# Padded and offset placement of the high/low split operands and weight buffers, with small SBUF tiles merged to pay for the space

A Trainium2 kernel in Tile, reviewed for correctness before it was run.

## The reference

~~~python
import math
import jax, jax.numpy as jnp
from jax import lax
import numpy as np
D_MODEL = 2048
BATCH = 1
SEQ = 256
DEPTH = 1
DEC_BATCH = 8
DEC_SEQ = 8
PAST_LEN = 2048
PAGE_SIZE = 128
D_A = D_MODEL // 2
CHUNK = 128
SGU_GROUPS = 8
SGU_HEAD = D_A // SGU_GROUPS
D_B = D_MODEL // 2
CONV_WIDTH = 31
N_MEM = 256
N_MEM_HEADS = 4
D_C = D_MODEL // 2
MEM_HEAD_DIM = D_C // N_MEM_HEADS
N_BRANCH = 3
D_FF = 4 * D_MODEL
N_IN = 2 * D_A + 2 * D_B + D_C + N_BRANCH * D_MODEL
SPLITS = [D_A, 2 * D_A, 2 * D_A + D_B, 2 * D_A + 2 * D_B, 2 * D_A + 2 * D_B + D_C]
EPS = 1e-6
kernel_name = "gated_parallel_sgu_conformer_memattn_decoder_step"
def rms_norm(x, g):
    xf = x.astype(jnp.float32)
    y = xf * lax.rsqrt(jnp.mean(xf * xf, axis=-1, keepdims=True) + EPS)
    return (y * g.astype(jnp.float32)).astype(x.dtype)
def layer_norm(x, g, b):
    xf = x.astype(jnp.float32)
    mu = jnp.mean(xf, axis=-1, keepdims=True)
    xc = xf - mu
    y = xc * lax.rsqrt(jnp.mean(xc * xc, axis=-1, keepdims=True) + EPS)
    return (y * g.astype(jnp.float32) + b.astype(jnp.float32)).astype(x.dtype)
def mem_kv(mem, mem_norm_g, w_mem_kv):
    b = mem.shape[0]
    kv = rms_norm(mem, mem_norm_g) @ w_mem_kv
    k, v = jnp.split(kv, 2, axis=-1)
    return (k.reshape(b, N_MEM, N_MEM_HEADS, MEM_HEAD_DIM),
            v.reshape(b, N_MEM, N_MEM_HEADS, MEM_HEAD_DIM))
def causal_dwconv(c_ext, conv_w, conv_b):
    out = lax.conv_general_dilated(
        c_ext, conv_w[:, None, :].astype(c_ext.dtype), window_strides=(1,), padding='VALID',
        dimension_numbers=('NWC', 'WIO', 'NWC'), feature_group_count=D_B)
    return out + conv_b
def layer(x, mem_k, mem_v, conv_hist,
          attn_norm_g, w_in, b_gate, sgu_ln_g, sgu_ln_b, sgu_w, sgu_b, w_a_out,
          conv_w, conv_b, conv_ln_g, conv_ln_b, w_b_out, w_c_out, w_o,
          mlp_norm_g, w_up, w_down):
    bsz, s, _ = x.shape
    h = rms_norm(x, attn_norm_g)
    z = h @ w_in
    u, v, glu_a, glu_b, q, gates = jnp.split(z, SPLITS, axis=-1)
    u = jax.nn.gelu(u)
    v = layer_norm(jax.nn.gelu(v), sgu_ln_g, sgu_ln_b)
    n = min(s, CHUNK)
    vc = v.reshape(bsz, s // n, n, SGU_GROUPS, SGU_HEAD)
    w_s = sgu_w[:, :n, :n] * jnp.tril(jnp.ones((n, n), dtype=sgu_w.dtype))
    mixed = jnp.einsum('gts,bcsgh->bctgh', w_s, vc) + sgu_b[:, :n].T[None, None, :, :, None]
    y_a = (u * mixed.reshape(bsz, s, D_A)) @ w_a_out
    c = glu_a * jax.nn.sigmoid(glu_b)
    c_ext = jnp.concatenate([conv_hist.astype(c.dtype), c], axis=1)
    dc = causal_dwconv(c_ext, conv_w, conv_b)
    y_b = jax.nn.silu(layer_norm(dc, conv_ln_g, conv_ln_b)) @ w_b_out
    new_hist = c_ext[:, -(CONV_WIDTH - 1):]
    qh = q.reshape(bsz, s, N_MEM_HEADS, MEM_HEAD_DIM)
    scores = jnp.einsum('bshd,bmhd->bhsm', qh, mem_k).astype(jnp.float32) / math.sqrt(MEM_HEAD_DIM)
    probs = jax.nn.softmax(scores, axis=-1).astype(mem_v.dtype)
    o = jnp.einsum('bhsm,bmhd->bshd', probs, mem_v).reshape(bsz, s, D_C)
    y_c = o @ w_c_out
    g = jax.nn.sigmoid(gates + b_gate).reshape(bsz, s, N_BRANCH, D_MODEL)
    merged = g[:, :, 0] * y_a + g[:, :, 1] * y_b + g[:, :, 2] * y_c
    x = x + merged @ w_o
    h2 = rms_norm(x, mlp_norm_g)
    x = x + jnp.square(jax.nn.relu(h2 @ w_up)) @ w_down
    return x, new_hist, v
def setup_inputs(seed: int = 0) -> dict:
    key = jax.random.key(seed)
    ks = jax.random.split(key, 32)
    f32 = jnp.float32
    def nrm(k, shape, scale):
        return jax.random.normal(k, shape, f32) * scale
    return {
        "x_prompt": nrm(ks[0], (BATCH, SEQ, D_MODEL), 1.0),
        "x_sample": nrm(ks[1], (DEC_BATCH, DEC_SEQ, D_MODEL), 1.0),
        "mem_prompt": nrm(ks[2], (BATCH, N_MEM, D_MODEL), 1.0),
        "cache_mem_k": nrm(ks[3], (DEPTH, DEC_BATCH, N_MEM, N_MEM_HEADS, MEM_HEAD_DIM), 1.0),
        "cache_mem_v": nrm(ks[4], (DEPTH, DEC_BATCH, N_MEM, N_MEM_HEADS, MEM_HEAD_DIM), 1.0),
        "state_conv": nrm(ks[5], (DEPTH, DEC_BATCH, CONV_WIDTH - 1, D_B), 0.5),
        "attn_norm_g": 1.0 + nrm(ks[6], (DEPTH, D_MODEL), 0.02),
        "w_in": nrm(ks[7], (DEPTH, D_MODEL, N_IN), D_MODEL ** -0.5),
        "b_gate": nrm(ks[8], (DEPTH, N_BRANCH * D_MODEL), 0.02),
        "sgu_ln_g": 1.0 + nrm(ks[9], (DEPTH, D_A), 0.02),
        "sgu_ln_b": nrm(ks[10], (DEPTH, D_A), 0.02),
        "sgu_w": nrm(ks[11], (DEPTH, SGU_GROUPS, CHUNK, CHUNK), CHUNK ** -0.5),
        "sgu_b": 1.0 + nrm(ks[12], (DEPTH, SGU_GROUPS, CHUNK), 0.1),
        "w_a_out": nrm(ks[13], (DEPTH, D_A, D_MODEL), D_A ** -0.5),
        "conv_w": nrm(ks[14], (DEPTH, CONV_WIDTH, D_B), CONV_WIDTH ** -0.5),
        "conv_b": nrm(ks[15], (DEPTH, D_B), 0.02),
        "conv_ln_g": 1.0 + nrm(ks[16], (DEPTH, D_B), 0.02),
        "conv_ln_b": nrm(ks[17], (DEPTH, D_B), 0.02),
        "w_b_out": nrm(ks[18], (DEPTH, D_B, D_MODEL), D_B ** -0.5),
        "mem_norm_g": 1.0 + nrm(ks[19], (DEPTH, D_MODEL), 0.02),
        "w_mem_kv": nrm(ks[20], (DEPTH, D_MODEL, 2 * D_C), D_MODEL ** -0.5),
        "w_c_out": nrm(ks[21], (DEPTH, D_C, D_MODEL), D_C ** -0.5),
        "w_o": nrm(ks[22], (DEPTH, D_MODEL, D_MODEL), D_MODEL ** -0.5),
        "mlp_norm_g": 1.0 + nrm(ks[23], (DEPTH, D_MODEL), 0.02),
        "w_up": nrm(ks[24], (DEPTH, D_MODEL, D_FF), D_MODEL ** -0.5),
        "w_down": nrm(ks[25], (DEPTH, D_FF, D_MODEL), D_FF ** -0.5),
        "final_norm_g": 1.0 + nrm(ks[26], (D_MODEL,), 0.02),
    }
def reference(x_prompt, x_sample, mem_prompt, cache_mem_k, cache_mem_v, state_conv,
              attn_norm_g, w_in, b_gate, sgu_ln_g, sgu_ln_b, sgu_w, sgu_b, w_a_out,
              conv_w, conv_b, conv_ln_g, conv_ln_b, w_b_out, mem_norm_g, w_mem_kv,
              w_c_out, w_o, mlp_norm_g, w_up, w_down, final_norm_g):
    xp, xs = x_prompt, x_sample
    mk_p, mv_p, hist_p, hist_s, chunk_v_s = [], [], [], [], []
    for l in range(DEPTH):
        lw = (attn_norm_g[l], w_in[l], b_gate[l], sgu_ln_g[l], sgu_ln_b[l], sgu_w[l], sgu_b[l],
              w_a_out[l], conv_w[l], conv_b[l], conv_ln_g[l], conv_ln_b[l], w_b_out[l],
              w_c_out[l], w_o[l], mlp_norm_g[l], w_up[l], w_down[l])
        k_p, v_p = mem_kv(mem_prompt, mem_norm_g[l], w_mem_kv[l])
        zero_hist = jnp.zeros((xp.shape[0], CONV_WIDTH - 1, D_B), xp.dtype)
        xp, hp, _ = layer(xp, k_p, v_p, zero_hist, *lw)
        xs, hs, vs = layer(xs, cache_mem_k[l], cache_mem_v[l], state_conv[l], *lw)
        mk_p.append(k_p)
        mv_p.append(v_p)
        hist_p.append(hp)
        hist_s.append(hs)
        chunk_v_s.append(vs)
    y_prompt = rms_norm(xp, final_norm_g)
    y_sample = rms_norm(xs, final_norm_g)
    new_mem_k_prompt = jnp.stack(mk_p, axis=0)
    new_mem_v_prompt = jnp.stack(mv_p, axis=0)
    new_conv_state_prompt = jnp.stack(hist_p, axis=0)
    new_conv_state_sample = jnp.stack(hist_s, axis=0)
    new_chunk_v_sample = jnp.stack(chunk_v_s, axis=0)
    return (y_prompt, y_sample, new_mem_k_prompt, new_mem_v_prompt,
            new_conv_state_prompt, new_conv_state_sample, new_chunk_v_sample)
_first_inputs = setup_inputs
def setup_inputs(seed=0):
    import zlib
    import numpy as np
    out = dict(_first_inputs(seed))
    spreads = {}
    factors = {'b_gate': 8.0,
     'sgu_ln_g': 8.101,
     'sgu_ln_b': 8.314,
     'conv_b': 4.237,
     'conv_ln_g': 7.497,
     'conv_ln_b': 8.0,
     'mem_norm_g': 8.462,
     'mlp_norm_g': 3.375,
     'final_norm_g': 8.342,
     'cache_mem_k': 3.377,
     'cache_mem_v': 2.689,
     'sgu_b': 4.321}
    for name, (base, spread) in spreads.items():
        noise = np.random.default_rng([zlib.crc32(name.encode()), seed]).standard_normal(out[name].shape)
        drawn = base * np.exp(spread * noise) if base else spread * noise
        out[name] = __import__('jax').numpy.asarray(drawn.astype(out[name].dtype))
    for name, factor in factors.items():
        out[name] = (out[name] * factor).astype(out[name].dtype)
    return out
_narrow_inputs = setup_inputs
def setup_inputs(seed=0):
    out = dict(_narrow_inputs(seed))
    wider = {'sgu_ln_g': 3.2,
     'sgu_ln_b': 3.2,
     'conv_ln_g': 3.41,
     'conv_ln_b': 3.21,
     'final_norm_g': 3.25}
    for name, times in wider.items():
        mean = out[name].mean()
        out[name] = (mean + times * (out[name] - mean)).astype(out[name].dtype)
    return out
_drawn_inputs = setup_inputs
def setup_inputs(seed=0):
    import zlib
    import numpy as np
    out = dict(_drawn_inputs(seed))
    spreads = {}
    factors = {}
    for name, (base, spread) in spreads.items():
        noise = np.random.default_rng([zlib.crc32(name.encode()), seed]).standard_normal(out[name].shape)
        drawn = base * np.exp(spread * noise) if base else spread * noise
        out[name] = __import__('jax').numpy.asarray(drawn.astype(out[name].dtype))
    for name, factor in factors.items():
        out[name] = (out[name] * factor).astype(out[name].dtype)
    return out
~~~

## The kernel before

This version passed the check below.

Parts that the change does not touch are left out, as marked.

~~~python
from collections import defaultdict
from contextlib import ExitStack
import concourse.bass as bass
import concourse.tile as tile
from concourse import mybir
from concourse.masks import make_identity
from concourse._compat import with_exitstack
F32 = mybir.dt.float32
F32R = mybir.dt.float32r
AF = mybir.ActivationFunctionType
ALU = mybir.AluOpType
AX = mybir.AxisListType
D = 2048
NP, NS, NT = 256, 64, 320
DEPTH_LOAD = 4
RAW_BUFS = 3
DEPTH_SPLIT = 2
EPS = 1e-6
CONV_PACE = 0.75
WARM = 5
class PacedVector:
    HALF = ("tensor_scalar", "tensor_copy")
    def __init__(self, engine):
        self.engine = engine
# ... lines 25 to 42 left out
):
    nc = tc.nc
    V = PacedVector(nc.vector)
    pool = ctx.enter_context(tc.tile_pool(name="sb", bufs=1))
    psum = ctx.enter_context(tc.tile_pool(name="ps", bufs=1, space=bass.MemoryType.PSUM))
    counter = [0]
    def sb(shape, tag, dt=F32, bufs=1, name=None):
        counter[0] += 1
        return pool.tile(shape, dt, tag=tag, name=f"{name or tag}_{counter[0]}", bufs=bufs)
    def ps_main(shape):
        counter[0] += 1
        return psum.tile(shape, F32, tag="main", name=f"acc_{counter[0]}", bufs=6)
    def ps_misc(shape):
        counter[0] += 1
        return psum.tile(shape, F32, tag="misc", name=f"misc_{counter[0]}", bufs=2)
    def tmp():
        return sb([128, NT], "tr", bufs=3)
    def f32(ap):
        return ap.bitcast(F32)
    def split(hi, lo, src):
        nc.scalar.activation(hi, src, AF.Copy)
        V.tensor_tensor(out=lo, in0=src, in1=f32(hi), op=ALU.subtract)
    def split_scaled(hi, lo, src, g):
        nc.scalar.activation(hi, src, AF.Copy, scale=g)
        V.scalar_tensor_tensor(
            out=lo, in0=src, scalar=g, in1=f32(hi), op0=ALU.mult, op1=ALU.subtract
        )
    delayed = []
    clock = [0]
    def after(n, fn):
        delayed.append((clock[0] + n, fn))
    def run_delayed():
        clock[0] += 1
# ... lines 76 to 79 left out
    def newton(r, v, t):
        V.tensor_tensor(out=t, in0=r, in1=r, op=ALU.mult)
        V.tensor_tensor(out=t, in0=t, in1=v, op=ALU.mult)
        V.tensor_scalar(t, t, -0.5, 1.5, op0=ALU.mult, op1=ALU.add)
        V.tensor_tensor(out=r, in0=r, in1=t, op=ALU.mult)
    def flush():
        while delayed:
            delayed.pop(0)[1]()
    def rstd_chain(v, r, t, sums, scale, then=None, gap=1, between=()):
        V.tensor_scalar(v, sums, scale, EPS, op0=ALU.mult, op1=ALU.add)
        def root():
            nc.scalar.activation(r, v, AF.Sqrt)
# ... lines 92 to 104 left out
    def rstd_row(v, sums, scale):
        r = sb([128, NT], "rstd")
        rstd_chain(v, r, tmp, sums, scale)
        return r
# ... lines 109 to 147 left out
    for g in groups:
        first[g["key"]] = len(halves)
        for h in range(g["nk"] // 2):
            halves.append((g, h))
    NH = len(halves)
    ends = [h == g["nk"] // 2 - 1 and g["kind"] == "T" for g, h in halves]
    raws, parts = {}, {}
    issued = [0, 0, 0]
    def pieces(j):
        return (slice(0, 1), slice(1, 2)) if j == 0 else (slice(0, 2),)
    def load_to(i):
        while issued[0] <= min(i, NH - 1):
# ... lines 160 to 164 left out
            for ks in pieces(j):
                nc.sync.dma_start(t[:, ks], src[:, ks])
            raws[j] = t
            issued[0] += 1
    def split_part(j, k):
        g, h = halves[j]
        hi, t = parts[j][:2]
        nc.scalar.activation(hi[:, k], t[:, k], AF.Copy, scale=col("attn_g", 2 * h + k))
    def residue_part(j, k):
        g, h = halves[j]
        hi, t, lo = parts[j]
        V.scalar_tensor_tensor(
            out=lo[:, k], in0=t[:, k], scalar=col("attn_g", 2 * h + k),
            in1=f32(hi[:, k]), op0=ALU.mult, op1=ALU.subtract,
        )
    def split_alloc(j):
        hi = sb([128, 2, 512], "whi", F32R, bufs=3, name="whi")
        parts[j] = [hi, raws.pop(j)]
    def residue_alloc(j):
        parts[j].append(sb([128, 2, 512], "wlo", F32R, bufs=3, name="wlo"))
    def split_to(i):
        while issued[1] <= min(i, NH - 1):
            j = issued[1]
            issued[1] += 1
            split_alloc(j)
            if halves[j][0]["src"] is win:
                for k in range(2):
                    split_part(j, k)
            else:
                nc.scalar.activation(parts[j][0], parts[j][1], AF.Copy)
    def residue_to(i):
        while issued[2] <= min(i, NH - 1):
# ... lines 197 to 202 left out
            else:
                hi, t, lo = parts[j]
                V.tensor_tensor(out=lo, in0=t, in1=f32(hi), op=ALU.subtract)
    side = defaultdict(list)
    def spread(lo, hi, steps):
        slots = [i for i in range(lo, hi) if not ends[i]] or [lo]
        for s, fn in enumerate(steps):
            side[slots[s * len(slots) // len(steps)]].append(fn)
    def later(at, fn):
        side[at].append(fn)
    S = {}
    def prologue():
# ... lines 215 to 218 left out
        xn = sb([128, 2, D], "T1", name="xn")
        xs = sb([64, D], "T2", name="xs")
        xp_v = x_prompt[0].rearrange("(t p) d -> p t d", p=128)
        xs_v = x_sample.rearrange("b s d -> (b s) d")
# ... lines 223 to 226 left out
        S["x_load"] = x_load
        for j, (c0, w) in enumerate(((0, 256), (256, 256), (512, 512))):
            x_load(c0, w)
            load_to(j)
        S["ones"] = sb([128, 128], "ones")
        V.memset(S["ones"], 1.0 / 1024)
        wp = ps_misc([128, 512])
        for _ in range(WARM):
            nc.tensor.matmul(wp[:, :128], S["ones"], S["ones"], start=True, stop=True)
        warm = sb([128, 1], "warm")
        nc.scalar.activation(warm, S["ones"][:, 0:1], AF.Copy)
        S["xss"] = sb([128, 3, 4], "xss")
        V.memset(S["xss"], 1.0)
        ident = sb([128, 128], "ident")
        make_identity(nc, ident)
        S["ident"] = ident
        r0 = 0
        S["col"] = {"attn_g": 104}
        for name, src, n in (
            ("mlp_g", mlp_g, 16), ("mem_g", mem_g, 16), ("b_gate", b_gate, 48),
            ("conv_b", conv_b, 8), ("conv_ln_g", conv_ln_g, 8), ("conv_ln_b", conv_ln_b, 8),
        ):
            nc.gpsimd.dma_start(rest[r0:r0 + n, :], src[0].rearrange("(r c) -> r c", c=128))
            S["col"][name] = r0
            r0 += n
        vecs = sb([128, 120], "vecs")
        S["vecs"] = vecs
        vp = ps_misc([128, 512])
        nc.tensor.transpose(vp[:, :16], ag, ident[:16, :16])
        V.tensor_copy(vecs[:, 104:120], vp[:, :16])
        S["hh"] = sb([128, 16, NT], "HH", F32R, name="hh")
        S["hl"] = sb([128, 16, NT], "HL", F32R, name="hl")
        S["toks"] = [(xn[:, 0], 128, 0), (xn[:, 1], 128, 128), (xs, 64, 256)]
        split_alloc(0)
        residue_alloc(0)
        issued[1] = issued[2] = 1
        for k in range(2):
            x_in_step(k)
            split_part(0, k)
            residue_part(0, k)
        load_to(3)
        S["x_load"](1024, 512)
    def x_in_step(m):
        pt = ps_misc([128, 512])
        for a, p, c0 in S["toks"]:
            nc.tensor.transpose(
                pt[:, c0:c0 + p], a[:, 128 * m:128 * (m + 1)], S["ident"][:p, :p]
            )
        split(S["hh"][:, m], S["hl"][:, m], pt[:, :NT])
    def early_steps():
        ident = S["ident"]
        ss = {}
        def vec_step():
            vp = ps_misc([128, 512])
            nc.tensor.transpose(vp[:, :104], S["rest"], ident[:104, :104])
            nc.scalar.activation(S["vecs"][:, :104], vp[:, :104], AF.Copy)
            mask = sb([128, 4], "rowmask")
            V.tensor_reduce(
                mask, ident.rearrange("p (h b s) -> p b h s", h=4, b=4), axis=AX.XY, op=ALU.add
            )
            S["mask"] = mask
        def sq_step(c, i):
            a, p, c0 = S["toks"][i]
            d = sb([128, 512], "at", bufs=3)
            nc.scalar.activation(
                d[:p], a[:, 512 * c:512 * (c + 1)], AF.Square, accum_out=S["xss"][:p, i, c:c + 1]
            )
        def rstd_step():
            tot = sb([128, 3], "xst3")
            V.tensor_reduce(tot, S["xss"], axis=AX.X, op=ALU.add)
            ss["r"] = rstd_col(tot, 1.0 / D, 3, spread_step)
        def spread_step():
            for i, (a, p, c0) in enumerate(S["toks"]):
                b = ss[i] = sb([128, 128], "at", bufs=3)
                V.tensor_copy(b[:p], ss["r"][:p, i:i + 1].to_broadcast([p, 128]))
        def row_step():
            pr = ps_misc([128, 512])
            for i, (a, p, c0) in enumerate(S["toks"]):
                nc.tensor.matmul(pr[:, c0:c0 + p], ss[i][:p], ident[:p, :p], start=True, stop=True)
            S["rstd1"] = sb([128, NT], "rstd1")
            nc.scalar.activation(S["rstd1"], pr[:, :NT], AF.Copy)
# ... lines 308 to 314 left out
    def conv_setup():
        ident = S["ident"]
        cx = [sb([128, 4, 590], "T3a", name="cx0"), sb([128, 4, 590], "T3b", name="cx1")]
        S["cx"] = cx
        S["dc"] = sb([128, 8, NT], "T6", name="dc")
        hist = sb([120, 2, 1024], "T4a", name="hist")
        cwn = sb([31, 1024], "T4b", name="cwn")
        for g in range(2):
            nc.sync.dma_start(
                hist[:, g], state_conv[0, 4 * g:4 * g + 4].rearrange("b t c -> (b t) c")
            )
        nc.sync.dma_start(cwn, conv_w[0])
        nc.sync.dma_start(out_hist_s[0, :, 0:14, :], state_conv[0, :, 8:22, :])
        for t in cx:
            nc.gpsimd.memset(t[:, :, 0:30], 0.0)
        cw = sb([128, 8, 31], "cw")
        S["cw"] = cw
        steps = []
        def cw_step():
            p = ps_misc([128, 8, 64])
            for ct in range(8):
                nc.tensor.transpose(
                    p[:, ct, :31], cwn[:, 128 * ct:128 * (ct + 1)], ident[:31, :31]
                )
            nc.scalar.activation(cw, p[:, :, :31], AF.Copy)
        steps.append(cw_step)
        def hist_step(ct):
            p = ps_misc([128, 2, 256])
# ... lines 343 to 352 left out
        for ct in range(8):
            steps.append(lambda ct=ct: hist_step(ct))
        return steps
    def cx_of(ct):
        return S["cx"][ct // 4][:, ct % 4]
    def conv_step(ct, w):
        c = cx_of(ct)
        cs = c[:, 286:590].rearrange("p (b w) -> p b w", w=38)
        o = S["dc"][:, ct, 0:NP]
        os_ = S["dc"][:, ct, NP:NT].rearrange("p (b s) -> p b s", s=8)
        wc = S["cw"][:, ct, w:w + 1]
        for out, src in ((o, c[:, w:w + NP]), (os_, cs[:, :, w:w + 8])):
            if w == 0:
                V.tensor_scalar(out, src, wc, col("conv_b", ct), op0=ALU.mult, op1=ALU.add)
            else:
                V.scalar_tensor_tensor(
                    out=out, in0=src, scalar=wc, in1=out, op0=ALU.mult, op1=ALU.add
                )
    def conv_state_steps():
# ... lines 372 to 400 left out
    def conv_ln_steps():
# ... lines 402 to 404 left out
        def sum_step(c0, c1):
            if c0 == 1:
                st["acc"] = sb([128, NT], "lnacc", name="lnacc")
                V.tensor_tensor(out=st["acc"], in0=dc[:, 0], in1=dc[:, 1], op=ALU.add)
                c0 = 2
            for c in range(c0, c1):
                V.tensor_tensor(out=st["acc"], in0=st["acc"], in1=dc[:, c], op=ALU.add)
        steps.append(lambda: sum_step(1, 4))
        steps.append(lambda: sum_step(4, 8))
        def mean_step():
            st["m"] = ps_misc([128, 512])
# ... lines 416 to 422 left out
        def sq_step(c0, c1):
            for c in range(c0, c1):
                if c == 0:
                    nc.scalar.activation(st["acc"], dc[:, 0], AF.Square)
                else:
                    t = tmp()
                    nc.scalar.activation(t, dc[:, c], AF.Square)
                    V.tensor_tensor(out=st["acc"], in0=st["acc"], in1=t, op=ALU.add)
        for c in range(0, 8, 2):
            steps.append(lambda c=c: sq_step(c, c + 2))
        def var_step():
            v = ps_misc([128, 512])
            nc.tensor.matmul(v[:, :NT], S["ones"], st["acc"], start=True, stop=True)
            st["r"] = rstd_row(st["acc"], v[:, :NT], 1.0)
        steps.append(var_step)
        return steps, st
    def silu_step(c, st):
# ... lines 440 to 442 left out
        g, b = col("conv_ln_g", c), col("conv_ln_b", c)
        V.tensor_tensor(out=z, in0=z, in1=st["r"], op=ALU.mult)
        after(1, lambda: nc.scalar.activation(sg, z, AF.Sigmoid, bias=b, scale=g))
        def scale():
            V.tensor_scalar(z, z, g, b, op0=ALU.mult, op1=ALU.add)
            V.tensor_tensor(out=z, in0=z, in1=sg, op=ALU.mult)
        after(2, scale)
    def yb_step(c):
        if c == 0:
            S["yb"] = [sb([128, 8, NT], t, F32R, name="yb") for t in ("T4a", "T4b")]
        split(S["yb"][0][:, c], S["yb"][1][:, c], S["dc"][:, c])
    def sgu_setup():
        ident = S["ident"]
        reg = sb([128, 2560], "T4b", name="sgureg")
        wn = reg[:, 0:1024].rearrange("p (g s) -> p g s", g=8)
        wT = reg[:, 1024:2048].rearrange("p (g t) -> p g t", g=8)
        bd = reg[:, 2048:2560].rearrange("p (g t) -> p g t", g=8)
        S["wT"], S["bd"] = wT, bd
        nc.gpsimd.dma_start(wn, sgu_w[0].rearrange("g t s -> t g s"))
# ... lines 462 to 473 left out
        def bd_step():
            for b in range(8):
                nc.gpsimd.dma_start(
                    bd[64 + 8 * b:72 + 8 * b, :, 8 * b:8 * b + 8], wT[0:8, :, 0:8]
                )
            lngb = sb([128, 2, 1024], "T5", name="lngb")
            nc.gpsimd.dma_start(lngb[:, 0], sgu_ln_g[0].partition_broadcast(128))
            nc.gpsimd.dma_start(lngb[:, 1], sgu_ln_b[0].partition_broadcast(128))
            S["lngb"] = lngb
        steps.append(bd_step)
        return steps
    def vnat_alloc():
        v01 = sb([128, 2, 1024], "T7", name="vnat01")
        v2b = sb([128, 2, 1024], "T4a", name="vnat2")
        S["vnat"] = (v01[:, 0], v01[:, 1], v2b[:, 0])
        S["sgub"] = v2b[:, 1].rearrange("p (g t) -> p g t", g=8)
# ... lines 490 to 492 left out
    TOKW = (0, 128, 192)
# ... lines 494 to 497 left out
        nc.scalar.activation(
            S["vnat"][tt][:, 512 * n:512 * (n + 1)], p.rearrange("p a b -> p (a b)"), AF.Copy
        )
    def v_ln_steps():
        vn = S["vnat"]
        st = {}
        def stats(tt):
            if tt == 0:
                st["mv"] = sb([128, 3, 2], "bnmv")
            bs = sb([128, 2, 6], "bnst", bufs=2)
            for i in range(2):
                V.bn_stats(bs[:, i], vn[tt][:, 512 * i:512 * (i + 1)])
            V.bn_aggr(st["mv"][:, tt], bs)
        def rstd():
            st["r"] = rstd_col(st["mv"][:, :, 1], 1.0, 3)
        def scale(tt, half):
            if tt == 0 and half == 0:
                flush()
            cs = slice(512 * half, 512 * (half + 1))
# ... lines 517 to 521 left out
            V.scalar_tensor_tensor(
                out=v, in0=v, scalar=st["r"][:, tt:tt + 1], in1=S["lngb"][:, 1, cs],
                op0=ALU.mult, op1=ALU.add,
            )
            if tt == 2 and half == 1:
# ... lines 527 to 529 left out
        return (
            [lambda t=t: stats(t) for t in range(3)] + [rstd]
            + [lambda t=t, h=h: scale(t, h) for h in range(2) for t in range(3)]
        )
    def mix_step(g):
# ... lines 535 to 541 left out
        nc.tensor.matmul(
            p[:, NP:NT], vn[2][64:128, cs], S["bd"][64:128, g], start=True, stop=True
        )
        t = tmp()
        def finish():
            V.tensor_tensor(
                out=t[:, 0:NP].rearrange("p (c t) -> p c t", c=2),
                in0=p[:, 0:NP].rearrange("p (c t) -> p c t", c=2),
                in1=sgub[:, g:g + 1, :].to_broadcast([128, 2, 128]), op=ALU.add,
            )
            V.tensor_tensor(
                out=t[:, NP:NT].rearrange("p (b s) -> p b s", b=8),
                in0=p[:, NP:NT].rearrange("p (b s) -> p b s", b=8),
                in1=sgub[:, g:g + 1, 0:8].to_broadcast([128, 8, 8]), op=ALU.add,
            )
            V.tensor_tensor(out=u, in0=u, in1=t, op=ALU.mult)
        after(1, finish)
    def ya_step(g):
        if g == 0:
            flush()
            S["ya"] = sb([128, 2, 8, NT], "T2", F32R, name="ya")
        split(S["ya"][:, 0, g], S["ya"][:, 1, g], S["u"][:, g])
    def mem_load(i):
        if i == 0:
            S["mem"] = [None, None]
            S["mss"] = sb([128, 2, 2], "mss")
        t = sb([128, 2, 1024], ("T7", "T4a")[i], name="mem")
        nc.sync.dma_start(
            t, mem_prompt[0, :, 1024 * i:1024 * (i + 1)].rearrange("(t p) d -> p t d", p=128)
        )
        S["mem"][i] = t
    def mem_sq_step(i, t):
        for c in range(2):
            d = sb([128, 512], "at", bufs=3)
            src = S["mem"][i][:, t, 512 * c:512 * (c + 1)]
            acc = sb([128, 1], "ss", bufs=3)
            nc.scalar.activation(d, src, AF.Square, accum_out=acc)
            tot = S["mss"][:, 0, t:t + 1]
            if i == 0 and c == 0:
                V.tensor_copy(tot, acc)
            else:
                V.tensor_tensor(out=tot, in0=tot, in1=acc, op=ALU.add)
        if i == 1 and t == 1:
            S["mrstd"] = sb([128, 2], "mrstd")
            r = rstd_col(
                S["mss"][:, 0], 1.0 / D, 2, lambda: V.tensor_copy(S["mrstd"], r)
            )
    def mem_tr_step(k):
        if k == 0:
            S["mh"] = sb([128, 16, 256], "T1", F32R, name="mh")
            S["ml"] = sb([128, 16, 256], "T2", F32R, name="ml")
        p = ps_misc([128, 2, 256])
        for t in range(2):
# ... lines 595 to 599 left out
    def kT_step(n, t, kn):
        if n == 0 and t == 0:
            S["kT"] = sb([128, 8, 256], "T7", name="kT")
        p = ps_misc([128, 4, 128])
        for j in range(4):
            nc.tensor.transpose(p[:, j], kn[:, 128 * j:128 * (j + 1)], S["ident"])
        nc.scalar.activation(S["kT"][:, 4 * n:4 * n + 4, 128 * t:128 * (t + 1)], p, AF.Copy)
    def attn_prompt_steps(h):
        st = {}
        kt = (2 * h, 2 * h + 1)
        def scores():
            if h == 0:
                S["ob"] = sb([128, 2, 8, NT], "T2", F32R, name="ob")
            st["sc"] = ps_misc([128, 2, 256])
            for t in range(2):
                for j in range(2):
                    nc.tensor.matmul(
                        st["sc"][:, t], S["q"][:, kt[j], 128 * t:128 * (t + 1)],
                        S["kT"][:, kt[j]], start=(j == 0), stop=(j == 1),
                    )
            after(1, peak)
            after(2, soft)
            after(3, scale)
        def peak():
            mx = sb([128, 2], "mx", bufs=2)
            V.reduce_max(mx, st["sc"], axis=AX.X)
            st["nb"] = sb([128, 2], "nb", bufs=2)
            V.tensor_scalar(st["nb"], mx, -1.0 / 16, None, op0=ALU.mult)
        def soft():
            st["p"] = sb([128, 2, 256], "at", bufs=3)
            st["sm"] = sb([128, 2], "sm", bufs=2)
            for t in range(2):
                nc.scalar.activation(
                    st["p"][:, t], st["sc"][:, t], AF.Exp, bias=st["nb"][:, t:t + 1],
                    scale=1.0 / 16, accum_out=st["sm"][:, t:t + 1],
                )
        def scale():
            r = sb([128, 2], "rr", bufs=2)
            V.reciprocal(r, st["sm"])
            for t in range(2):
                V.tensor_scalar(st["p"][:, t], st["p"][:, t], r[:, t:t + 1], None, op0=ALU.mult)
        def tr():
            pp = ps_misc([128, 2, 256])
            for mt in range(2):
                for t in range(2):
                    nc.tensor.transpose(
                        pp[:, mt, 128 * t:128 * (t + 1)],
# ... lines 647 to 649 left out
            nc.scalar.activation(st["pT"], pp, AF.Copy)
        def pv():
            o = ps_misc([128, 2, 256])
            for j in range(2):
                for mt in range(2):
                    nc.tensor.matmul(
                        o[:, j], S["vn"][:, mt, 128 * kt[j]:128 * (kt[j] + 1)],
                        st["pT"][:, mt], start=(mt == 0), stop=(mt == 1),
                    )
            split(S["ob"][:, 0, 2 * h:2 * h + 2, 0:NP], S["ob"][:, 1, 2 * h:2 * h + 2, 0:NP], o)
        return [scores, tr, pv]
    cache_seq = []
    for g in range(2):
        cache_seq += [("k", 4 * g + b) for b in range(4)] + [("v", 4 * g + b) for b in range(4)]
    cache_tiles = {}
    cache_next = [0]
    def cache_load():
        j = cache_next[0]
        if j >= len(cache_seq):
            return
        cache_next[0] += 1
        kind, b = cache_seq[j]
        t = sb([128, 2, 1024], ("T7", "T4a")[j % 2], name="cache")
        src = (cache_k if kind == "k" else cache_v)[0, b].rearrange("m h d -> m (h d)")
        nc.gpsimd.dma_start(t, src.rearrange("(t p) c -> p t c", p=128))
        cache_tiles[(kind, b)] = t
    def attn_sample_steps(g):
        st = {}
        steps = []
        def tr_k(b, i):
            k = cache_tiles[("k", b)]
            if i == 0:
                st["kT"] = sb([128, 8, 256], "T4b", name="kTb")
            p = ps_misc([128, 2, 256])
            for j in range(2):
# ... lines 685 to 690 left out
            if i == 3:
                cache_tiles.pop(("k", b))
                cache_load()
        def scores(b):
            sc = ps_misc([128, 512])
            for j in range(2):
                for h in range(4):
                    nc.tensor.matmul(
                        sc[32 * h:32 * h + 32, 0:256],
                        S["q"][:, 2 * h + j, NP + 32 * g:NP + 32 * g + 32],
                        st["kT"][:, 2 * h + j], start=(j == 0), stop=(j == 1),
                    )
            nb = sb([128, 2], "nb", bufs=2)
            sm = sb([128, 2], "sm", bufs=2)
            p = st["p"] = tmp()
            def peak():
                mx = sb([128, 2], "mx", bufs=2)
                V.reduce_max(mx[:, 0:1], sc[:, 0:256], axis=AX.X)
                V.tensor_scalar(nb[:, 0:1], mx[:, 0:1], -1.0 / 16, None, op0=ALU.mult)
            def soft():
                nc.scalar.activation(
                    p[:, 0:256], sc[:, 0:256], AF.Exp, bias=nb[:, 0:1], scale=1.0 / 16,
                    accum_out=sm[:, 0:1],
                )
            def scale():
                r = sb([128, 2], "rr", bufs=2)
                V.reciprocal(r[:, 0:1], sm[:, 0:1])
                V.tensor_scalar(
                    p[:, 0:256], p[:, 0:256], r[:, 0:1], S["mask"][:, b % 4:b % 4 + 1],
                    op0=ALU.mult, op1=ALU.mult,
                )
            after(1, peak)
            after(2, soft)
            after(3, scale)
        def tr_p(b):
# ... lines 726 to 734 left out
        def pv(b):
# ... lines 736 to 739 left out
            for mt in range(2):
                for h in range(4):
# ... lines 742 to 746 left out
                    )
            cache_tiles.pop(("v", b))
            cache_load()
            if b4 == 3:
                st["os"] = tmp()
                nc.scalar.activation(st["os"][:, 0:256], st["o"][:, 0:256], AF.Copy)
        def fin():
            pp = ps_misc([128, 2, 256])
            for j in range(2):
                nc.tensor.transpose(
                    pp[:, j, 0:128], st["os"][:, 128 * j:128 * (j + 1)], S["ident"]
                )
            ob = S["ob"]
            for j in range(2):
                src = pp[:, j, 0:128].rearrange("p (h c) -> p h c", h=4)
                hi = ob[:, 0].rearrange("p (h j) t -> p h j t", j=2)[:, :, j, NP + 32 * g:NP + 32 * g + 32]
                lo = ob[:, 1].rearrange("p (h j) t -> p h j t", j=2)[:, :, j, NP + 32 * g:NP + 32 * g + 32]
                split(hi, lo, src)
        def T(b):
            return [lambda i=i: tr_k(b, i) for i in range(4)]
        def P(b):
            return [lambda: tr_p(b)]
        b0 = 4 * g
        steps += T(b0)
        for b in range(b0, b0 + 3):
            n = T(b + 1)
            steps += [lambda b=b: scores(b)] + n[:2] + P(b) + n[2:]
        v = [lambda b=b: pv(b) for b in range(b0, b0 + 4)]
        steps += [lambda: scores(b0 + 3)] + v[:2] + P(b0 + 3) + v[2:]
        return steps, fin
    def res_of(m):
        return S["res"][:, m]
    def x_back_step(m):
        if m == 0:
            S["res"] = sb([128, 16, NT], "T2", name="res")
        V.tensor_tensor(
            out=res_of(m), in0=f32(S["hh"][:, m]), in1=f32(S["hl"][:, m]), op=ALU.add
        )
    def mlp_rstd():
        p = ps_misc([128, 512])
        nc.tensor.matmul(p[:, :NT], S["ones"], S["sqacc"], start=True, stop=True)
        S["rstd2"] = rstd_row(S["sqacc"], p[:, :NT], 0.5)
    def final_load():
        S["fg"] = sb([128, D], "T7", name="fg")
        nc.gpsimd.dma_start(S["fg"], final_g.partition_broadcast(128))
        S["yn"] = [sb([128, D], t, name="yn") for t in ("T3a", "T3b", "T5")]
        S["fss"] = sb([128, 3, 8], "xss")
        V.memset(S["fss"], 0.0)
    def yn_of(tt):
        return S["yn"][tt]
    def final_step(n, tt):
        p = ps_misc([128, 4, 128])
        for i in range(4):
            nc.tensor.transpose(p[:, i], res_of(4 * n + i)[:, TOKW[tt]:TOKW[tt] + 128], S["ident"])
        flat = p.rearrange("p a b -> p (a b)")
        cs = slice(512 * n, 512 * (n + 1))
        d = sb([128, 512], "at", bufs=3)
        nc.scalar.activation(d, flat, AF.Square, accum_out=S["fss"][:, tt, n:n + 1])
        V.tensor_tensor(out=yn_of(tt)[:, cs], in0=flat, in1=S["fg"][:, cs], op=ALU.mult)
    def final_tile(m):
        p = (ps_misc if m % 2 else ps_main)([128, 512])
        for tt in range(3):
            nc.tensor.transpose(
                p[:, 128 * tt:128 * (tt + 1)], res_of(m)[:, TOKW[tt]:TOKW[tt] + 128], S["ident"]
            )
        return p
# ... lines 813 to 817 left out
            nc.scalar.activation(d, src, AF.Square, accum_out=acc)
    def final_gain(m, p, tts=(0, 1, 2)):
        cs = slice(128 * m, 128 * (m + 1))
        for tt in tts:
            V.tensor_tensor(
                out=yn_of(tt)[:, cs], in0=p[:, 128 * tt:128 * (tt + 1)], in1=S["fg"][:, cs],
                op=ALU.mult,
            )
    def final_out(tiles):
        ss = sb([128, 3], "xst3")
        V.tensor_reduce(ss, S["fss"], axis=AX.X, op=ALU.add)
        r = rstd_col(
            ss, 1.0 / D, 3, gap=0,
            between=(
                lambda: final_gain(15, tiles[15], (0,)), lambda: final_gain(15, tiles[15], (1,)),
                lambda: final_gain(15, tiles[15], (2,)),
            ),
        )
        ys = y_sample.rearrange("b s d -> (b s) d")
# ... lines 837 to 847 left out
            k += 1
            if tt < 2:
                nc.sync.dma_start(y_prompt[0, 128 * tt:128 * (tt + 1), cs], y)
            else:
                nc.sync.dma_start(ys[:, cs], y[64:128])
    def operand(key, kk):
        kind = key[0]
        if kind in ("wA", "wC"):
            t = S[{"wA": "ya", "wC": "ob"}[kind]]
            return t[:, 0, kk], t[:, 1, kk]
        if kind == "wB":
            return S["yb"][0][:, kk], S["yb"][1][:, kk]
        if kind == "wo":
            return S["moh"][kk // 8][:, kk % 8], S["mol"][kk // 8][:, kk % 8]
        if kind == "up":
            return S["hh"][:, kk], S["hl"][:, kk]
        if kind == "down":
            return S["ah"][:, kk], S["al"][kk // 8][:, kk % 8]
        return S["hh"][:, kk], S["hl"][:, kk]
    gate = {}
    def act(out, in_, fn, **kw):
        nc.scalar.activation(out, in_, fn, **kw)
    def tt(out, in0, in1, op):
        V.tensor_tensor(out=out, in0=in0, in1=in1, op=op)
    def evac(key, mi, acc):
        kind, n = key
        a = acc[:, :NT]
        m = 4 * n + mi
# ... lines 876 to 897 left out
        if kind == "glu_a":
            g = gate[mi]
            def put():
                c = cx_of(m)
                tt(c[:, 30:286], a[:, :NP], g[:, :NP], ALU.mult)
                tt(
                    c[:, 286:590].rearrange("p (b w) -> p b w", w=38)[:, :, 30:38],
                    a[:, NP:].rearrange("p (b s) -> p b s", s=8),
                    g[:, NP:].rearrange("p (b s) -> p b s", s=8), ALU.mult,
                )
            return [put]
        if kind == "u":
            if m == 0:
                S["u"] = sb([128, 8, NT], "T3a", name="u")
            u = S["u"][:, m]
            def gelu():
# ... lines 914 to 916 left out
        if kind == "q":
            if m == 0:
                S["q"] = sb([128, 8, NT], "T5", name="q")
            return [lambda: tt(S["q"][:, m], a, S["rstd1"], ALU.mult)]
        if kind == "wC":
            return [lambda: tt(S["mg"][:, m], a, S["mg"][:, m], ALU.mult)]
        if kind in ("wA", "wB"):
            mg, g = S["mg"][:, m], gate[mi]
            if kind == "wB" and m == 0:
                S["moh"] = [sb([128, 8, NT], t, F32R, name="moh") for t in ("T3a", "T3b")]
                S["mol"] = [sb([128, 8, NT], t, F32R, name="mol") for t in ("T5", "T7")]
            stages = [lambda: tt(g, a, g, ALU.mult)]
            if kind == "wA":
                return stages + [lambda: tt(mg, mg, g, ALU.add)]
            hi, lo = S["moh"][m // 8][:, m % 8], S["mol"][m // 8][:, m % 8]
            def merge():
                tt(mg, mg, g, ALU.add)
                act(hi, mg, AF.Copy)
            return stages + [merge, lambda: tt(lo, mg, f32(hi), ALU.subtract)]
        if kind == "wo":
            if m == 0:
                S["sqacc"] = sb([128, NT], "lnacc", name="sqacc")
            r = res_of(m)
            t = tmp() if m else S["sqacc"]
            hi, lo = S["hh"][:, m], S["hl"][:, m]
            g = col("mlp_g", m)
            def add():
                tt(r, r, a, ALU.add)
                act(hi, r, AF.Copy, scale=g)
                act(t, r, AF.Square)
            def lower():
                V.scalar_tensor_tensor(
                    out=lo, in0=r, scalar=g, in1=f32(hi), op0=ALU.mult, op1=ALU.subtract
                )
                if m:
                    tt(S["sqacc"], S["sqacc"], t, ALU.add)
            return [add, lower]
        if kind == "up":
            if m == 0:
                S["ah"] = sb([128, 16, NT], "T1", F32R, name="ah")
                S["al"] = [sb([128, 8, NT], t, F32R, name="al") for t in ("T4a", "T4b")]
            t = tmp()
            hi, lo = S["ah"][:, m % 16], S["al"][m % 16 // 8][:, m % 8]
            def relu2():
                V.scalar_tensor_tensor(
                    out=t, in0=t, scalar=0.0, in1=t, op0=ALU.max, op1=ALU.mult
                )
                act(hi, t, AF.Copy)
            return [
                lambda: tt(t, a, S["rstd2"], ALU.mult), relu2,
                lambda: tt(lo, t, f32(hi), ALU.subtract),
            ]
        r = res_of(m % 16)
        return [lambda: tt(r, r, a, ALU.add)]
    pending = []
    def advance():
        for item in list(pending):
            item.pop(0)()
            if not item:
                pending.remove(item)
    def evac_kv(n, t, acc):
        r = S["mrstd"][:, t:t + 1]
        cs = slice(512 * (n % 2), 512 * (n % 2 + 1))
        if n < 2:
            dst = sb([128, 512], "at", bufs=3)
            i0 = first[("kv", n)] + 8
            side[i0].append(lambda: kT_step(n, t, dst))
        else:
            if n == 2 and t == 0:
                S["vn"] = sb([128, 2, 1024], "T4a", name="vn")
            dst = S["vn"][:, t, cs]
        nc.scalar.activation(dst, acc, AF.Copy, scale=r)
# ... lines 989 to 1148 left out
_INS = ['x_prompt', 'x_sample', 'mem_prompt', 'cache_mem_k', 'cache_mem_v', 'state_conv', 'attn_norm_g',
# ... lines 1150 to 1152 left out
_OUTS = [((1, 256, 2048), 'float32'), ((8, 8, 2048), 'float32'), ((1, 1, 256, 4, 256), 'float32'),
         ((1, 1, 256, 4, 256), 'float32'), ((1, 1, 30, 1024), 'float32'), ((1, 8, 30, 1024), 'float32'),
         ((1, 8, 8, 1024), 'float32')]
def kernel(**inputs):
# ... lines 1157 to 1163 left out
    for name in _INS:
        a = _np.ascontiguousarray(inputs[name])
        arrays[f"in_{name}_dram"] = a
        args.append(nc.dram_tensor(f"in_{name}_dram", a.shape, _mybir.dt.from_np(a.dtype), kind="ExternalInput").ap())
    for i, (shape, dtype) in enumerate(_OUTS):
        dt = _mybir.dt.from_np(_np.dtype(dtype))
        args.append(nc.dram_tensor(f"out_{i}_dram", shape, dt, kind="ExternalOutput").ap())
# ... lines 1171 to 1176 left out
~~~

## The change

The kernel multiplies fp32 data as a rounded high part plus a low residue. This version moves those parts to chosen 32-byte offsets inside slightly larger SBUF tiles: the weight halves, the input, and the branch and MLP operands. Weight buffers become six single-slot tags indexed by `j % 3` and the part, instead of two tags of three slots. The room comes from merging small tiles: the conv taps share the `rstd` slot, the softmax scalars share one `soft` tile, and several statistics tiles move into existing tags.

~~~diff
--- before.py
+++ after.py
@@ -11,8 +11,11 @@
 ALU = mybir.AluOpType
 AX = mybir.AxisListType
 D = 2048
 NP, NS, NT = 256, 64, 320
+HL_OFF, HL_PAD = (0, 8, 16, 24), 32
+LO = 8
+YB, AL, MOH, MOL = (0, 0), (8, 0), (0, 0), (8, 0)
 DEPTH_LOAD = 4
 RAW_BUFS = 3
 DEPTH_SPLIT = 2
 EPS = 1e-6
@@ -56,8 +59,17 @@
         counter[0] += 1
         return psum.tile(shape, F32, tag="misc", name=f"misc_{counter[0]}", bufs=2)
     def tmp():
         return sb([128, NT], "tr", bufs=3)
+    def block(tag, name, off):
+        flat = sb([128, 8 * NT + off], tag, F32R, name=name)
+        return flat[:, off:off + 8 * NT].rearrange("p (k t) -> p k t", t=NT)
+    def both(tag, name):
+        flat = sb([128, 16 * NT + LO], tag, F32R, name=name)
+        return [
+            flat[:, o:o + 8 * NT].rearrange("p (k t) -> p k t", t=NT)
+            for o in (0, 8 * NT + LO)
+        ]
     def f32(ap):
         return ap.bitcast(F32)
     def split(hi, lo, src):
         nc.scalar.activation(hi, src, AF.Copy)
@@ -176,13 +188,16 @@
         V.scalar_tensor_tensor(
             out=lo[:, k], in0=t[:, k], scalar=col("attn_g", 2 * h + k),
             in1=f32(hi[:, k]), op0=ALU.mult, op1=ALU.subtract,
         )
+    def weights(j, part, name):
+        off = 8 * ((5 * (j // 8) + 3 * j) // (1, 4)[part] % 4)
+        flat = sb([128, 1056], f"w{2 * (j % 3) + part}", F32R, name=name)
+        return flat[:, off:off + 1024].rearrange("p (k n) -> p k n", k=2)
     def split_alloc(j):
-        hi = sb([128, 2, 512], "whi", F32R, bufs=3, name="whi")
-        parts[j] = [hi, raws.pop(j)]
+        parts[j] = [weights(j, 0, "whi"), raws.pop(j)]
     def residue_alloc(j):
-        parts[j].append(sb([128, 2, 512], "wlo", F32R, bufs=3, name="wlo"))
+        parts[j].append(weights(j, 1, "wlo"))
     def split_to(i):
         while issued[1] <= min(i, NH - 1):
             j = issued[1]
             issued[1] += 1
@@ -232,9 +247,9 @@
         V.memset(S["ones"], 1.0 / 1024)
         wp = ps_misc([128, 512])
         for _ in range(WARM):
             nc.tensor.matmul(wp[:, :128], S["ones"], S["ones"], start=True, stop=True)
-        warm = sb([128, 1], "warm")
+        warm = sb([128, 1], "ss", bufs=3)
         nc.scalar.activation(warm, S["ones"][:, 0:1], AF.Copy)
         S["xss"] = sb([128, 3, 4], "xss")
         V.memset(S["xss"], 1.0)
         ident = sb([128, 128], "ident")
@@ -253,10 +268,12 @@
         S["vecs"] = vecs
         vp = ps_misc([128, 512])
         nc.tensor.transpose(vp[:, :16], ag, ident[:16, :16])
         V.tensor_copy(vecs[:, 104:120], vp[:, :16])
-        S["hh"] = sb([128, 16, NT], "HH", F32R, name="hh")
-        S["hl"] = sb([128, 16, NT], "HL", F32R, name="hl")
+        hh = sb([128, 16 * NT], "HH", F32R, name="hh")
+        hl = sb([128, 16 * NT + HL_PAD], "HL", F32R, name="hl")
+        S["hh"] = [hh[:, NT * k:NT * (k + 1)] for k in range(16)]
+        S["hl"] = [hl[:, NT * k + HL_OFF[k // 4]:][:, :NT] for k in range(16)]
         S["toks"] = [(xn[:, 0], 128, 0), (xn[:, 1], 128, 128), (xs, 64, 256)]
         split_alloc(0)
         residue_alloc(0)
         issued[1] = issued[2] = 1
@@ -271,17 +288,18 @@
         for a, p, c0 in S["toks"]:
             nc.tensor.transpose(
                 pt[:, c0:c0 + p], a[:, 128 * m:128 * (m + 1)], S["ident"][:p, :p]
             )
-        split(S["hh"][:, m], S["hl"][:, m], pt[:, :NT])
+        split(S["hh"][m], S["hl"][m], pt[:, :NT])
     def early_steps():
         ident = S["ident"]
         ss = {}
         def vec_step():
             vp = ps_misc([128, 512])
             nc.tensor.transpose(vp[:, :104], S["rest"], ident[:104, :104])
             nc.scalar.activation(S["vecs"][:, :104], vp[:, :104], AF.Copy)
-            mask = sb([128, 4], "rowmask")
+            S["keep"] = sb([128, 8], "keep")
+            mask = S["keep"][:, 0:4]
             V.tensor_reduce(
                 mask, ident.rearrange("p (h b s) -> p b h s", h=4, b=4), axis=AX.XY, op=ALU.add
             )
             S["mask"] = mask
@@ -291,9 +309,9 @@
             nc.scalar.activation(
                 d[:p], a[:, 512 * c:512 * (c + 1)], AF.Square, accum_out=S["xss"][:p, i, c:c + 1]
             )
         def rstd_step():
-            tot = sb([128, 3], "xst3")
+            tot = sb([128, 3], "ss", bufs=3)
             V.tensor_reduce(tot, S["xss"], axis=AX.X, op=ALU.add)
             ss["r"] = rstd_col(tot, 1.0 / D, 3, spread_step)
         def spread_step():
             for i, (a, p, c0) in enumerate(S["toks"]):
@@ -326,9 +344,9 @@
         nc.sync.dma_start(cwn, conv_w[0])
         nc.sync.dma_start(out_hist_s[0, :, 0:14, :], state_conv[0, :, 8:22, :])
         for t in cx:
             nc.gpsimd.memset(t[:, :, 0:30], 0.0)
-        cw = sb([128, 8, 31], "cw")
+        cw = sb([128, 8, 31], "rstd")
         S["cw"] = cw
         steps = []
         def cw_step():
             p = ps_misc([128, 8, 64])
@@ -448,9 +466,9 @@
             V.tensor_tensor(out=z, in0=z, in1=sg, op=ALU.mult)
         after(2, scale)
     def yb_step(c):
         if c == 0:
-            S["yb"] = [sb([128, 8, NT], t, F32R, name="yb") for t in ("T4a", "T4b")]
+            S["yb"] = [block("T4a", "yb", YB[0]), block("T4b", "yb", YB[1])]
         split(S["yb"][0][:, c], S["yb"][1][:, c], S["dc"][:, c])
     def sgu_setup():
         ident = S["ident"]
         reg = sb([128, 2560], "T4b", name="sgureg")
@@ -503,9 +521,9 @@
         st = {}
         def stats(tt):
             if tt == 0:
                 st["mv"] = sb([128, 3, 2], "bnmv")
-            bs = sb([128, 2, 6], "bnst", bufs=2)
+            bs = sb([128, 2, 6], "rs", bufs=2)
             for i in range(2):
                 V.bn_stats(bs[:, i], vn[tt][:, 512 * i:512 * (i + 1)])
             V.bn_aggr(st["mv"][:, tt], bs)
         def rstd():
@@ -558,14 +576,14 @@
         after(1, finish)
     def ya_step(g):
         if g == 0:
             flush()
-            S["ya"] = sb([128, 2, 8, NT], "T2", F32R, name="ya")
-        split(S["ya"][:, 0, g], S["ya"][:, 1, g], S["u"][:, g])
+            S["ya"] = both("T2", "ya")
+        split(S["ya"][0][:, g], S["ya"][1][:, g], S["u"][:, g])
     def mem_load(i):
         if i == 0:
             S["mem"] = [None, None]
-            S["mss"] = sb([128, 2, 2], "mss")
+            S["mss"] = S["keep"][:, 4:8].rearrange("p (a b) -> p a b", a=2)
         t = sb([128, 2, 1024], ("T7", "T4a")[i], name="mem")
         nc.sync.dma_start(
             t, mem_prompt[0, :, 1024 * i:1024 * (i + 1)].rearrange("(t p) d -> p t d", p=128)
         )
@@ -581,9 +599,9 @@
                 V.tensor_copy(tot, acc)
             else:
                 V.tensor_tensor(out=tot, in0=tot, in1=acc, op=ALU.add)
         if i == 1 and t == 1:
-            S["mrstd"] = sb([128, 2], "mrstd")
+            S["mrstd"] = sb([128, 2], "bnmv")
             r = rstd_col(
                 S["mss"][:, 0], 1.0 / D, 2, lambda: V.tensor_copy(S["mrstd"], r)
             )
     def mem_tr_step(k):
@@ -608,9 +626,9 @@
         st = {}
         kt = (2 * h, 2 * h + 1)
         def scores():
             if h == 0:
-                S["ob"] = sb([128, 2, 8, NT], "T2", F32R, name="ob")
+                S["ob"] = both("T2", "ob")
             st["sc"] = ps_misc([128, 2, 256])
             for t in range(2):
                 for j in range(2):
                     nc.tensor.matmul(
@@ -620,22 +638,22 @@
             after(1, peak)
             after(2, soft)
             after(3, scale)
         def peak():
-            mx = sb([128, 2], "mx", bufs=2)
+            st["q"] = sb([128, 4, 2], "soft", bufs=2)
+            mx, st["nb"] = st["q"][:, 0], st["q"][:, 1]
             V.reduce_max(mx, st["sc"], axis=AX.X)
-            st["nb"] = sb([128, 2], "nb", bufs=2)
             V.tensor_scalar(st["nb"], mx, -1.0 / 16, None, op0=ALU.mult)
         def soft():
             st["p"] = sb([128, 2, 256], "at", bufs=3)
-            st["sm"] = sb([128, 2], "sm", bufs=2)
+            st["sm"] = st["q"][:, 2]
             for t in range(2):
                 nc.scalar.activation(
                     st["p"][:, t], st["sc"][:, t], AF.Exp, bias=st["nb"][:, t:t + 1],
                     scale=1.0 / 16, accum_out=st["sm"][:, t:t + 1],
                 )
         def scale():
-            r = sb([128, 2], "rr", bufs=2)
+            r = st["q"][:, 3]
             V.reciprocal(r, st["sm"])
             for t in range(2):
                 V.tensor_scalar(st["p"][:, t], st["p"][:, t], r[:, t:t + 1], None, op0=ALU.mult)
         def tr():
@@ -655,9 +673,9 @@
                     nc.tensor.matmul(
                         o[:, j], S["vn"][:, mt, 128 * kt[j]:128 * (kt[j] + 1)],
                         st["pT"][:, mt], start=(mt == 0), stop=(mt == 1),
                     )
-            split(S["ob"][:, 0, 2 * h:2 * h + 2, 0:NP], S["ob"][:, 1, 2 * h:2 * h + 2, 0:NP], o)
+            split(S["ob"][0][:, 2 * h:2 * h + 2, 0:NP], S["ob"][1][:, 2 * h:2 * h + 2, 0:NP], o)
         return [scores, tr, pv]
     cache_seq = []
     for g in range(2):
         cache_seq += [("k", 4 * g + b) for b in range(4)] + [("v", 4 * g + b) for b in range(4)]
@@ -699,22 +717,20 @@
                         sc[32 * h:32 * h + 32, 0:256],
                         S["q"][:, 2 * h + j, NP + 32 * g:NP + 32 * g + 32],
                         st["kT"][:, 2 * h + j], start=(j == 0), stop=(j == 1),
                     )
-            nb = sb([128, 2], "nb", bufs=2)
-            sm = sb([128, 2], "sm", bufs=2)
+            q = sb([128, 4, 2], "soft", bufs=2)
+            mx, nb, sm, r = (q[:, i] for i in range(4))
             p = st["p"] = tmp()
             def peak():
-                mx = sb([128, 2], "mx", bufs=2)
                 V.reduce_max(mx[:, 0:1], sc[:, 0:256], axis=AX.X)
                 V.tensor_scalar(nb[:, 0:1], mx[:, 0:1], -1.0 / 16, None, op0=ALU.mult)
             def soft():
                 nc.scalar.activation(
                     p[:, 0:256], sc[:, 0:256], AF.Exp, bias=nb[:, 0:1], scale=1.0 / 16,
                     accum_out=sm[:, 0:1],
                 )
             def scale():
-                r = sb([128, 2], "rr", bufs=2)
                 V.reciprocal(r[:, 0:1], sm[:, 0:1])
                 V.tensor_scalar(
                     p[:, 0:256], p[:, 0:256], r[:, 0:1], S["mask"][:, b % 4:b % 4 + 1],
                     op0=ALU.mult, op1=ALU.mult,
@@ -758,10 +774,10 @@
                 )
             ob = S["ob"]
             for j in range(2):
                 src = pp[:, j, 0:128].rearrange("p (h c) -> p h c", h=4)
-                hi = ob[:, 0].rearrange("p (h j) t -> p h j t", j=2)[:, :, j, NP + 32 * g:NP + 32 * g + 32]
-                lo = ob[:, 1].rearrange("p (h j) t -> p h j t", j=2)[:, :, j, NP + 32 * g:NP + 32 * g + 32]
+                hi = ob[0].rearrange("p (h j) t -> p h j t", j=2)[:, :, j, NP + 32 * g:NP + 32 * g + 32]
+                lo = ob[1].rearrange("p (h j) t -> p h j t", j=2)[:, :, j, NP + 32 * g:NP + 32 * g + 32]
                 split(hi, lo, src)
         def T(b):
             return [lambda i=i: tr_k(b, i) for i in range(4)]
         def P(b):
@@ -779,9 +795,9 @@
     def x_back_step(m):
         if m == 0:
             S["res"] = sb([128, 16, NT], "T2", name="res")
         V.tensor_tensor(
-            out=res_of(m), in0=f32(S["hh"][:, m]), in1=f32(S["hl"][:, m]), op=ALU.add
+            out=res_of(m), in0=f32(S["hh"][m]), in1=f32(S["hl"][m]), op=ALU.add
         )
     def mlp_rstd():
         p = ps_misc([128, 512])
         nc.tensor.matmul(p[:, :NT], S["ones"], S["sqacc"], start=True, stop=True)
@@ -823,9 +839,9 @@
                 out=yn_of(tt)[:, cs], in0=p[:, 128 * tt:128 * (tt + 1)], in1=S["fg"][:, cs],
                 op=ALU.mult,
             )
     def final_out(tiles):
-        ss = sb([128, 3], "xst3")
+        ss = sb([128, 3], "ss", bufs=3)
         V.tensor_reduce(ss, S["fss"], axis=AX.X, op=ALU.add)
         r = rstd_col(
             ss, 1.0 / D, 3, gap=0,
             between=(
@@ -853,18 +869,18 @@
     def operand(key, kk):
         kind = key[0]
         if kind in ("wA", "wC"):
             t = S[{"wA": "ya", "wC": "ob"}[kind]]
-            return t[:, 0, kk], t[:, 1, kk]
+            return t[0][:, kk], t[1][:, kk]
         if kind == "wB":
             return S["yb"][0][:, kk], S["yb"][1][:, kk]
         if kind == "wo":
             return S["moh"][kk // 8][:, kk % 8], S["mol"][kk // 8][:, kk % 8]
         if kind == "up":
-            return S["hh"][:, kk], S["hl"][:, kk]
+            return S["hh"][kk], S["hl"][kk]
         if kind == "down":
             return S["ah"][:, kk], S["al"][kk // 8][:, kk % 8]
-        return S["hh"][:, kk], S["hl"][:, kk]
+        return S["hh"][kk], S["hl"][kk]
     gate = {}
     def act(out, in_, fn, **kw):
         nc.scalar.activation(out, in_, fn, **kw)
     def tt(out, in0, in1, op):
@@ -922,10 +938,10 @@
             return [lambda: tt(S["mg"][:, m], a, S["mg"][:, m], ALU.mult)]
         if kind in ("wA", "wB"):
             mg, g = S["mg"][:, m], gate[mi]
             if kind == "wB" and m == 0:
-                S["moh"] = [sb([128, 8, NT], t, F32R, name="moh") for t in ("T3a", "T3b")]
-                S["mol"] = [sb([128, 8, NT], t, F32R, name="mol") for t in ("T5", "T7")]
+                S["moh"] = [block(t, "moh", o) for t, o in zip(("T3a", "T3b"), MOH)]
+                S["mol"] = [block(t, "mol", o) for t, o in zip(("T5", "T7"), MOL)]
             stages = [lambda: tt(g, a, g, ALU.mult)]
             if kind == "wA":
                 return stages + [lambda: tt(mg, mg, g, ALU.add)]
             hi, lo = S["moh"][m // 8][:, m % 8], S["mol"][m // 8][:, m % 8]
@@ -937,9 +953,9 @@
             if m == 0:
                 S["sqacc"] = sb([128, NT], "lnacc", name="sqacc")
             r = res_of(m)
             t = tmp() if m else S["sqacc"]
-            hi, lo = S["hh"][:, m], S["hl"][:, m]
+            hi, lo = S["hh"][m], S["hl"][m]
             g = col("mlp_g", m)
             def add():
                 tt(r, r, a, ALU.add)
                 act(hi, r, AF.Copy, scale=g)
@@ -953,9 +969,9 @@
             return [add, lower]
         if kind == "up":
             if m == 0:
                 S["ah"] = sb([128, 16, NT], "T1", F32R, name="ah")
-                S["al"] = [sb([128, 8, NT], t, F32R, name="al") for t in ("T4a", "T4b")]
+                S["al"] = [block("T4a", "al", AL[0]), block("T4b", "al", AL[1])]
             t = tmp()
             hi, lo = S["ah"][:, m % 16], S["al"][m % 16 // 8][:, m % 8]
             def relu2():
                 V.scalar_tensor_tensor(
~~~

## The check

The check is the build for the chip, then a run in the instruction-level simulator with its race detector on. The run must end, and the outputs must be finite and agree with the reference within bounds. The ways it can end:

A. it passes
B. a data race: two accesses to the same memory (SBUF, PSUM or DRAM) that nothing orders, a PSUM bank conflict among them
C. a semaphore race: a wait that different increments can meet, or an increment or clear that is not ordered with a wait and can change what the wait sees
D. deadlock or hang: instructions wait on each other for ever, whether the build finds the cycle, the simulator stops, or the run times out
E. NaN or inf turns up in an output or on the way
F. wrong values: finite, but they differ from the reference by more than the check allows
G. a read of memory that was never written or still holds another tile's data, or an access out of bounds
H. the build refuses the kernel: no space, an operand or instruction that the hardware rules do not allow, or a check of the builder such as low-precision accumulation
I. the chip stops the program with an error

## The review, before the run

**SBUF space.** The kernel is near the usable limit, so the merge has to balance. This count takes 32-byte padding per partition.
- Growth is six weight tiles from 4096 to 4224 bytes (+768), HL (+128), and T2, T4a and T5 (+32 each). The total is 992.
- Savings are `cw` (992), `mx/nb/sm/rr` to `soft` (256 to 64, 192), `bnst` (128), and `warm`, `xst3`, `mrstd` and one of `rowmask`/`mss` (32 each, 128). The total is 1440.
- The new version is about 448 bytes smaller, so it fits if the old one did.

**Bounds of the offset views.**
- `weights`: the offset is at most 24, and 24 + 1024 = 1048 ≤ 1056.
- `hl`: k = 15 starts at 4800 + 24 and ends at 5144 ≤ 5152. `HL_OFF[k // 4]` never decreases, so neighbouring blocks cannot overlap.
- `both`: the second block is 2568 to 5128 in a tile of 5128.
- `block`: it allocates `8 * NT + off` and uses exactly the tail.
- Pad bytes are never read, and all offsets are multiples of 32 bytes, so fp32 alignment holds.

**Weight rotation.** `j` rises by one per allocation, so `w{2 * (j % 3) + part}` gives the same three-deep rotation as `bufs=3`. A changed offset in a reused slot is harmless, because each half is fully rewritten before the matmuls read it.

**`cw` in `rstd` (one slot).** `cw` is written in `cw_step` and read by every `conv_step`. The next visible writer is `rstd_row` in `var_step`, which depends on all of `dc` and hence on every conv step. `mlp_rstd` is later still. No cycle is possible.

**`mrstd` in `bnmv` (one slot).** `mv` lives from `stats` to the last `scale`; `mrstd` lives until `evac_kv` ends. `vnat01`, `mem` and `kT` all use T7 with one slot, and `vnat2`, `mem` and `vn` use T4a. The two phases therefore exclude each other in either order.

**`bnst` in `rs` (two slots).** Each `bs` dies at `bn_aggr`. The memory `r` is copied into `mrstd` and the early `r` dies in `spread_step`. The `v` layer-norm `r` comes after the three `bs`. The hidden `rstd_col` presumably uses `rs` with two slots.

**`soft` (two slots).** The tile now lives from `peak` to `scale`, longer than the old pieces. In the sample path the next `scores` follows `tr_p`, so one tile is live. In the prompt path `tr(h)` needs the scaled `p`. A third `peak` would only wait for an earlier `scale`, which does not depend on it. The four columns are disjoint, and sample columns left unwritten are not read.

**`keep`.** `mask` uses 0:4 and `mss` uses 4:8. `mss` is first written by `tensor_copy` at `i == 0 and c == 0`. `mem_load(0)` needs `S["keep"]`, so `vec_step` must have been traced first. It is the first function defined in `early_steps`, but the schedule is hidden.

**`ss` (three slots).** `warm` is never read; the two totals are consumed by the first instruction of `rstd_chain`.

**Layouts.** `S["hh"]` and `S["hl"]` become lists. Every visible use (`x_in_step`, `x_back_step`, `operand`, the `wo` evacuation) is converted, as are `ya` and `ob`. The views keep dtype F32R and their former shapes, so matmul operands and `bitcast` behave as before.

**Races, PSUM, numerics.** There are no manual semaphores, PSUM tiles and start/stop flags are untouched, and no arithmetic changes. Tile orders the slot reuse.

The least trust goes to the merged small tags that rest on hidden lines: `rs`, `ss`, and the `keep` ordering. Nothing visible contradicts them.

A 84%, B 2%, C 1%, D 4%, E 1%, F 2%, G 2%, H 3%, I 1%

Forecast: A.

## The result

The version passed the check. It also gave the right result on a Trainium2 chip.

## Which parts matter

Each of these was run through the same check:

- the change without its part at lines 612 to 659 (from `S["ob"] = sb([128, 2, 8, NT], "T2", F32R, name="ob")`) of the kernel before: was refused by the build ("AssertionError: activation partition size mismatch: AP[0] has 2 partitions, AP[1] has 128 partitions /   line 1139, in decoder_step_kernel: fill(i, mi, 4, last) /   line 1077, in fill: side[i].pop(0)()")

## Why

The version passed, and one run with a part left out shows one place where the change is tightly coupled.

**`ya` and `ob` as lists.** `both` returns two views, so every user must index the list first and the columns second. The new `operand` does this with `return t[0][:, kk], t[1][:, kk]`, and the `fin` step with `hi = ob[0].rearrange(...)`. The run without lines 612 to 659 brought back the single tile `sb([128, 2, 8, NT], "T2", F32R, name="ob")`, its `split` line and the old softmax tiles of the prompt path, and kept the new readers. On that tile `ob[0]` picks partition 0 and leaves a shape of `[2, 8, NT]`, so the rearrange reads the 2 as partitions.

The build refused with "activation partition size mismatch: AP[0] has 2 partitions, AP[1] has 128 partitions", raised from a side step. This fits the `activation` inside `split(hi, lo, src)` in `fin`, where `src` has 128 partitions. The message does not name `fin`, so that link is a reading of the code. The run says nothing about the softmax merge undone in the same part, because the build stopped.

**Offset views.**
- In `weights` the offset is 8 times a value modulo 4, so at most 24, and 24 + 1024 = 1048 fits in 1056.
- In `hl` the last block starts at 4800 + 24 and ends at 5144 of 5152. `HL_OFF` rises, so block 3 ends at 1280 and block 4 begins at 1288. A falling table, such as 24 before 0, would make two blocks share 24 columns and would corrupt residues (not run).
- In `both` the second block ends at 2568 + 2560 = 5128, the exact size of the tile.

**Weight slots.** `f"w{2 * (j % 3) + part}"` gives each part three tags of one slot. `j` rises by one, so half `j` waits for the readers of half `j - 3`, as three rotating slots would. Leaving out `part` would put the high and low half of one `j` in one slot. The residue is computed from the high half, so the low tile's first write would need the high tile's release while reading it, a wait that cannot end (not run).

**`cw` in `rstd`.** `cw` is first written in `cw_step` and read by the conv steps. `rstd_row` in `var_step` comes later in code order, and its input sums all eight `dc` blocks. The later tile therefore waits only for readers that come before it. The width fits: 992 bytes of taps in a slot of 1280.

**`soft`.** Each trip gets one tile with four two-wide parts for the maximum, the maximum times -1/16, the sum and the reciprocal, so none overwrites another. The prompt path takes a fresh tile in `peak`, and the sample path takes one in `scores`.

**`keep`.** `mask` holds columns 0:4 and `mss` columns 4:8. `V.tensor_copy(tot, acc)` writes each sum before it is added to.

**Space.** By count, growth is 992 bytes per partition and savings are 1440. This takes `rs` as an existing tag with two slots of 64 bytes, which lies in lines not printed. Undoing the merges alone was not run, so nothing shows that the saved space was needed.

**Not settled.** The side-step schedule and `rstd_col` are not printed. The pass shows that the order of `vec_step` before `mem_load`, and the sharing of `rs` and `ss`, work in this build. The printed lines do not prove them. Nothing shown measures what the offsets gain.

## On a chip

A simulator pass leaves open whether the chip reads and writes the shifted views as intended, and what they cost in time. For the run reported, the first is closed by the correct result on a Trainium2 chip, and it agrees with the SBUF page of the Trainium skill, whose alignment rule asks that an operand start at a multiple of its element size; every offset is a multiple of 8 fp32 elements. Nothing shown settles the timing.

## The review in hindsight

The forecast was right. What decided it was following the merged tags by lifetime as far as the printed lines allow, for example that `rstd_row` in `var_step` "depends on all of `dc` and hence on every conv step", together with the bounds and the count of 992 bytes grown against 1440 saved. It also said openly that `rs`, `ss` and the order around `keep` rest on hidden lines.

One place was thin. The conversion of `ob` got only "as are `ya` and `ob`". The run with a part left out shows that this is where a half-done edit is refused by the build. The review did not mention `fin`, whose `ob[0].rearrange(...)` is right on a list and takes a single partition on a 4-D tile. Listing the producer, the prompt `split`, `fin` and `operand` would have checked this place on the printed lines. The conclusion itself was correct.

## What to carry to other kernels

When a tile becomes a list of views, list every producer and reader and check the first index of each: on a tile it selects partitions, on a list it selects a view, and the build here refused a mix of the two. When blocks are shifted inside a padded tile, compute the end of the last block and check that each block ends before the next begins; each start must also be a multiple of the element size, as the SBUF page says.
